# A change to a kernel

A Trainium2 kernel in raw Bass. Each change is traced through the code before it is run; then its result is given, and at the end why.

## The inputs

From the reference program:

~~~python
D_MODEL = 1024
BATCH = 1
SEQ = 512
DEPTH = 1
SB_HEADS = 8
SB_HEAD_DIM = 64
SB_WIDTH = SB_HEADS * SB_HEAD_DIM
SB_BLOCK = 128
GDN_HEADS = 4
GDN_HEAD_DIM = 128
GDN_WIDTH = GDN_HEADS * GDN_HEAD_DIM
GDN_CHUNK = 64
CONV_K = 4
EPS = 1e-6
SPLIT_SIZES = (3 * SB_WIDTH, SB_WIDTH, 3 * GDN_WIDTH, GDN_WIDTH, GDN_HEADS, GDN_HEADS, D_MODEL, D_MODEL)
N_IN = 3 * SB_WIDTH + SB_WIDTH + 3 * GDN_WIDTH + GDN_WIDTH + 2 * GDN_HEADS + 2 * D_MODEL
DIFF_HEADS = 4
DIFF_HEAD_DIM = 64
DIFF_WIDTH = DIFF_HEADS * 2 * DIFF_HEAD_DIM
FOX_HEADS = 8
FOX_HEAD_DIM = 64
FOX_WIDTH = FOX_HEADS * FOX_HEAD_DIM
MIX_WIDTH = DIFF_WIDTH + FOX_WIDTH
IN_COLS = 3 * DIFF_WIDTH + 3 * FOX_WIDTH + FOX_HEADS
D_FF = 4 * D_MODEL
N_BUCKETS = 32
MAX_DISTANCE = 128
Q_BLOCK = 128
NEG = -1e30
_drawn_inputs = setup_inputs
def setup_inputs(seed=0):
    out = dict(first_inputs(seed))
    for name, value in second_inputs(seed + 1).items():
        if name != "x":
            out[name + "_2"] = value
    return out
def setup_inputs(seed=0):
    import zlib
    import numpy as np
    out = dict(_drawn_inputs(seed))
    spreads = {}
    factors = {'b_f_2': 39.216, 'lam_q1_2': 26.158, 'lam_k1_2': 2.782, 'lam_q2_2': 8.0, 'lam_k2_2': 8.0}
    for name, (base, spread) in spreads.items():
        noise = np.random.default_rng([zlib.crc32(name.encode()), seed]).standard_normal(out[name].shape)
        drawn = base * np.exp(spread * noise) if base else spread * noise
        out[name] = __import__('jax').numpy.asarray(drawn.astype(out[name].dtype))
    for name, factor in factors.items():
        out[name] = (out[name] * factor).astype(out[name].dtype)
    return out
~~~

## The kernel

This version passes the check below. Parts that the changes do not touch are left out, as marked.

~~~python
import numpy as np
import concourse.bass as bass
from concourse import mybir
F32 = mybir.dt.float32
F32R = mybir.dt.float32r
BF16 = mybir.dt.bfloat16
ALU = mybir.AluOpType
ACT = mybir.ActivationFunctionType
AXX = mybir.AxisListType.X
P = 128
T, D = 512, 1024
NT, KT = T // P, D // P
KB = 1024
# ... lines 14 to 22 left out
def tile_bank(r, tile):
    return FIRST_BANKS[r][tile] if tile < 4 else tile % 2
SLABS_A = 0
SLABS_MERGE = 32
SLABS_BRANCH = 48
SLABS_OUT = 56
SLABS_B = 64
SLABS_OUT2 = 88
SLABS_UP = 96
# ... lines 32 to 38 stand in the diff
def bucket(dist, n_buckets=32, max_distance=128):
    exact = n_buckets // 2
    d = np.maximum(dist, 1).astype(np.float32)
# ... lines 42 to 62 left out
class Memory:
    def __init__(self, nc):
# ... lines 65 to 67 left out
        def at(name, address, shape, dt=F32):
            return nc.alloc_sbuf_tensor_at(name, shape, dt, offset=address, align_bytes=4).ap()
        self.hT = at("hT", cursor, [P, 2, KT, T], F32R)
# ... lines 71 to 86 left out
        r4 = cursor + (self.ring_at - cursor) % 512
# ... lines 88 to 113 left out
        self.banks = [nc.alloc_psum_tensor(f"bank{b}", [P, T], F32).ap() for b in range(8)]
        self.stage = at("stage", r4, [P, P])
        self.lam_v = [at(f"lam{n}", r4 + 1024 + 256 * n, [P, 64]) for n in range(4)]
        self.scr = at("norm_scratch", r4 + 2 * KB, [P, NT, D])
# ... lines 118 to 141 left out
        raw_a = off[0]
# ... lines 143 to 149 left out
        sums = off[0] + 7 * 2 * KB
        self.sbuf = [take(f"s{n}", [P, T]) for n in range(10)]
        self.stick_wT = (at("stick_wT0", sums, [P, 8, P]), at("stick_wT1", r4, [P, 32, P]))
        self.raw_tiles = [self.cin[:, n, 3:3 + T] for n in range(3)] + [self.rawsb[:, n, :] for n in range(4)] + [self.rawg]
        self.sig_gd = at("sig_gd", raw_a, [P, 8, T])
# ... lines 155 to 161 stand in the diff
        off[0] += 8 * KB
        self.rawb = take("rawb", [P, 6, T])
        self.cum = take("cum", [P, 4, T])
# ... lines 165 to 171 left out
        self.fox_v = at("fox_v", self.consts_at + 6 * 512, [P, T])
        self.qk_b = [take(f"qk{n}", [P, 2, T], F32R) for n in range(4)]
        self.bbuf = [take(f"b{n}", [P, T]) for n in range(8)]
# ... lines 175 to 179 left out
        self.scr4 = at("norm_scratch4", base + 12 * KB, [P, NT, D])
    def slab_k8(self, s):
        return self.ring[:, s].rearrange("p two (k n) -> p two k n", k=8)
    def slab_k2(self, s):
        return self.ring[:, s].rearrange("p two (k n) -> p two k n", k=2)
STICK_UNITS = ((0, 1), (2,), (3,))
# ... lines 186 to 191 stand in the diff
    return 4 * (t_ % 2) if h == 0 else 16 * (t_ % 2) + 4 * i
def stick_parts(u):
    at = 0
    for t_ in STICK_UNITS[u]:
        yield t_, at, at + (t_ + 1) * P
        at += (t_ + 1) * P
class Signals:
    def __init__(self, nc):
        one = nc.alloc_semaphore
        def four(name):
            return [one(f"{name}{n}") for n in range(4)]
        def two(name):
            return [one(f"{name}{n}") for n in range(2)]
        self.filled, self.slab_hi, self.slab_lo, self.slab_done = four("filled"), four("slab_hi"), four("slab_lo"), four("slab_done")
        self.x_in, self.rows_in, self.wab_in, self.mats_in, self.small_in = four("x_in"), one("rows_in"), one("wab_in"), one("mats_in"), one("small_in")
        self.skew_out, self.skew_in, self.x_again, self.post_in, self.forget_in = (
            one("skew_out"), one("skew_in"), one("x_again"), one("post_in"), one("forget_in"))
        self.memsets, self.cols_T, self.cols = one("memsets"), one("cols_T"), one("cols")
        self.n_sq, self.n_rstd, self.n_scaled = one("n_sq"), one("n_rstd"), one("n_scaled")
        self.n_T, self.hT_hi, self.hT_lo = one("n_T"), one("hT_hi"), one("hT_lo")
        self.small_dve, self.small_act, self.small_pe = one("small_dve"), one("small_act"), one("small_pe")
        self.w_zero = one("w_zero")
        self.tile_a = two("tile_a")
        self.delta_ps = one("delta_ps")
        self.decay_in, self.decay_exp, self.decay_diff = one("decay_in"), one("decay_exp"), one("decay_diff")
        self.g_out = one("g_out")
        self.conv = one("conv")
        self.q_sig, self.k_sig, self.v_sig, self.g_sig, self.sbg_sig = one("q_sig"), one("k_sig"), one("v_sig"), one("g_sig"), one("sbg_sig")
        self.q_dve, self.k_dve, self.v_dve, self.g_dve, self.sbg_dve = one("q_dve"), one("k_dve"), one("v_dve"), one("g_dve"), one("sbg_dve")
        self.q_sq, self.k_norm, self.k_gate = one("q_sq"), one("k_norm"), one("k_gate")
        self.gram_set, self.bk_kd, self.qg = one("gram_set"), one("bk_kd"), one("qg")
        self.diag, self.steps = one("diag"), one("steps")
        self.inv, self.lev_c, self.lev_ps, self.lev_y, self.lev_zero = one("inv"), one("lev_c"), one("lev_ps"), one("lev_y"), one("lev_zero")
        self.state_ps, self.state, self.w_set = one("state_ps"), one("state"), one("w_set")
        self.o_sum, self.o_dve, self.o_act, self.ogd_lo = one("o_sum"), one("o_dve"), one("o_act"), one("ogd_lo")
        self.sb_qk, self.sb_T, self.sb_v = one("sb_qk"), one("sb_T"), one("sb_v")
        self.sb_z, self.sb_wT, self.sb_av = two("sb_z"), two("sb_wT"), two("sb_av")
        self.sb_act, self.sb_w, self.sb_l, self.sb_x = two("sb_act"), two("sb_w"), two("sb_l"), two("sb_x")
        self.osb_dve, self.osb_hi = one("osb_dve"), one("osb_hi")
        self.mg_sig, self.mg_min = one("mg_sig"), one("mg_min")
        self.branch, self.br_hi = one("branch"), one("br_hi")
# ... lines 233 to 242 stand in the diff
        self.out = one("out_stored")
def v4(x):
    return x.rearrange("p (c f) -> p c f", c=4)
# ... lines 246 to 249 left out
def chunk(x, c):
    return x[:, c * P:(c + 1) * P]
def by_level(x, l):
    return x.rearrange("p (cb two w) -> p cb two w", two=2, w=1 << l)
def sync_program(nc, t, out, m, s):
    sp = nc.sync
    w1, w2 = t["w_in"], t["w_in_2"]
    def rows_of_x(j):
        sp.dma_start(m.x1[:, j, :], t["x"][0, j * P:(j + 1) * P, :]).then_inc(s.x_in[j], 16)
    def begin(n):
        if n >= 4:
            sp.wait_ge(s.slab_lo[n % 4], n // 4)
# ... lines 262 to 265 left out
    def tall(n, low, high, c0, high_k0):
        begin(n)
        sp.dma_start(raw_k8(n)[:, 0:4, :], columns(low, c0, 0)).then_inc(s.filled[n % 4], 16)
        sp.dma_start(raw_k8(n)[:, 4:8, :], columns(high, c0, high_k0)).then_inc(s.filled[n % 4], 16)
    def wide(n, w, k0, c0):
        begin(n)
        rows = w[0].rearrange("(k p) n -> p k n", p=P)
        slot = m.raw_ring[:, n % 4, :].rearrange("p (k n) -> p k n", k=2)
        for j in range(2):
            sp.dma_start(slot[:, j, :], rows[:, k0 + j, c0:c0 + 512]).then_inc(s.filled[n % 4], 16)
# ... lines 276 to 311 left out
    for n in range(8):
# ... lines 313 to 318 left out
        if n == 5:
            for q in range(4):
                sp.wait_ge(s.slab_done[q], (SLABS_BRANCH + 4 + q) // 4 + 1)
# ... lines 322 to 327 left out
    def sums_for(i):
        if i == 0:
            sp.wait_ge(s.cum_out, 16)
        if i > 1:
            sp.wait_ge(s.f_dve[0], 16 * (i - 2) + 13)
# ... lines 333 to 344 stand in the diff
            sums_for(2)
    for n in range(8):
        half, kk = divmod(n, 4)
        wide(SLABS_OUT2 + n, t["w_out_2"], 2 * kk if half else OUT2_K[kk], half * 512)
# ... lines 349 to 360 left out
    sp.wait_ge(s.out, 16 * 2 * NT)
def tensor_program(nc, m, s):
    pe = nc.tensor
    banks, mat = m.banks, m.mat
    ident = mat["ident"]
    class Tall:
        def __init__(self, slab, tiles, bank_free, done=0):
            self.slab, self.tiles, self.bank_free, self.at = slab, tiles, bank_free, 24 * done
        def to(self, end):
            while self.at < end:
                tile, term = divmod(self.at, 24)
                k, part = divmod(term, 3)
                n, bank = self.slab + tile, banks[tile % 2]
                if term == 0:
                    pe.wait_ge(s.slab_lo[n % 4], n // 4 + 1)
                    self.bank_free(tile)
                a, b = PARTS[part]
                p = pe.matmul(bank, m.slab_k8(n % 4)[:, a, k, :], m.hT[:, b, k, :], start=term == 0, stop=term == 23)
                if term == 23:
                    p.then_inc(s.slab_done[n % 4], 1)
                self.at += 1
        def rest(self):
            self.to(24 * self.tiles)
    def norm_transposes(scr, r, half):
        pe.wait_ge(s.n_scaled, 4 * r + 2 * half + 2)
        if half:
            pe.wait_ge(s.hT_lo, 16 * r + 8)
        for k in range(KT):
            o = banks[NORM_BANKS[r][half][k // 2]][:, HALF * (k % 2):HALF * (k % 2) + HALF]
            for j in range(2):
                p = pe.transpose(chunk(o, j), scr[:, 2 * half + j, k * P:(k + 1) * P], ident)
            if k % 2:
                p.then_inc(s.n_T, 1)
    def half_first(r, slab):
        f = slice(HALF, 2 * HALF)
        n, bank = slab, banks[tile_bank(r, 0)]
        for k in range(KT):
            pe.wait_ge(s.hT_hi, 16 * r + 8 + k + 1)
            for a in range(2):
                pe.matmul(bank[:, f], m.slab_k8(n % 4)[:, a, k, :], m.hT[:, 0, k, f], start=k == 0 and a == 0, stop=False)
        for k in range(KT):
            pe.wait_ge(s.hT_lo, 16 * r + 8 + k + 1)
            p = pe.matmul(bank[:, f], m.slab_k8(n % 4)[:, 0, k, :], m.hT[:, 1, k, f], start=False, stop=k == KT - 1)
        p.then_inc(s.slab_done[n % 4], 1)
    def half_tiles(r, slab, half, tiles=(0, 1, 2, 3)):
        f = slice(HALF * half, HALF * half + HALF)
        for tile in tiles:
            n, bank = slab + tile, banks[tile_bank(r, tile)]
            if half == 0:
                pe.wait_ge(s.slab_lo[n % 4], n // 4 + 1)
            for k in range(KT):
                if tile == 0:
                    pe.wait_ge(s.hT_lo, 16 * r + 8 * half + max(k + 1, 2))
                for part, (a, b) in enumerate(PARTS):
# ... lines 415 to 420 stand in the diff
                p = pe.matmul(acc[0:64, :], w[:, k, :], m.hT[:, b, k, :], start=k == 0 and b == 0, stop=k == KT - 1 and b == 1)
        return p
    def narrow_rows(sums, acc):
        for j in range(NT):
# ... lines 425 to 428 left out
    for _ in range(14):
        pe.matmul(banks[3], zeros[:, 0:P], zeros, start=True, stop=True)
    pe.wait_ge(s.rows_in, 16 * 6)
    pe.transpose(banks[2][:, 0:73], m.stage[0:73, :], ident[0:73, 0:73]).then_inc(s.cols_T, 1)
# ... lines 433 to 438 left out
    def tile_a_free(first):
        def wait(tile):
            if (first + tile) // 2:
                pe.wait_ge(s.tile_a[tile % 2], (first + tile) // 2)
        return wait
    tiles = Tall(SLABS_A, 8, tile_a_free(0), 4)
# ... lines 445 to 465 left out
    def delta_gate_rows():
        pe.wait_ge(s.cols, 2)
        pe.transpose(banks[4][0:16, 0:P], m.gcum.rearrange("p h c -> p (h c)"), ident).then_inc(s.cols_T, 1)
# ... lines 469 to 537 left out
        pe.matmul(chunk(banks[7], c), S, chunk(qg, c), start=True, stop=False)
# ... lines 539 to 549 left out
    qc, kc, vn, La, Lb, pa, pb, _, _, sgate = m.sbuf
# ... lines 551 to 559 left out
    def stick_z(i, u):
        for h in range(2):
            hp = slice(64 * h, 64 * h + 64)
# ... lines 563 to 577 left out
    def stick_av(i, pair):
# ... lines 579 to 583 left out
        for j in range(3, 2 - top, -1):
            for h in range(2):
                hp, v0 = slice(64 * h, 64 * h + 64), j * P + 64 * h
                low, high = stick_place(i, h, top - 1) + j - 4 + top, stick_place(i, h, top) + j - 3 + top
                if j > 3 - top:
                    o, weights = banks[4][hp, (top - 1) * P:(top + 1) * P], m.stick_wT[h][:, low:high + 1:high - low, :]
                else:
                    o, weights = banks[4][hp, top * P:(top + 1) * P], m.stick_wT[h][:, high, :]
# ... lines 592 to 596 left out
        tiles = Tall(SLABS_A + 8 * (i + 1), 8, tile_a_free(8 * (i + 1)))
# ... lines 598 to 662 left out
    tiles = Tall(SLABS_MERGE, 16, merge_free)
# ... lines 664 to 718 left out
    for c in range(8):
        n = SLABS_BRANCH + c
        ba, bb = banks[2 - 2 * (c % 2)], banks[3 - 2 * (c % 2)]
        pe.wait_ge(s.slab_lo[n % 4], n // 4 + 1)
# ... lines 723 to 726 left out
        for bank, src, k0 in ((ba, m.osb, 0), (bb, m.ogd, 4)):
# ... lines 728 to 730 left out
        p.then_inc(s.slab_done[n % 4], 1)
    def half_slab(n, src, kk, half_banks, rows, first, last, order=(0, 1, 2, 3), ready=lambda j: None):
# ... lines 733 to 740 left out
    def half_by_tokens(slab, src, half_banks, scr, r):
        for pair in range(2):
            for q in range(4):
                n = slab + q
                w = m.slab_k2(n % 4)
                if pair == 0:
                    pe.wait_ge(s.slab_lo[n % 4], n // 4 + 1)
# ... lines 748 to 756 left out
                if pair == 1:
                    p.then_inc(s.slab_done[n % 4], 1)
    def next_halves(slab, scr, r):
        half_tiles(r, slab, 0)
        norm_transposes(scr, r, 1)
        half_first(r, slab)
        half_tiles(r, slab, 1, (1, 2, 3))
    for q in range(4):
        n = SLABS_OUT + q
        pe.wait_ge(s.slab_lo[n % 4], n // 4 + 1)
        pe.wait_ge(s.branch, 4 * (8 if q == 3 else 6))
        for p in half_slab(n, m.merged, 2 * q, (4, 5, 6, 7), (0, 1), q == 0, q == 3):
# ... lines 769 to 788 stand in the diff
        if j < 3:
            pe.matmul(banks[7][0:8, (j + 1) * P:T].rearrange("p (c f) -> p c f", f=P), m.fl[:, j, :],
                      mat["ones"].unsqueeze(1).broadcast_to([P, 3 - j, P]), start=False, stop=False, skip_group_check=True)
# ... lines 792 to 825 stand in the diff
                p = pe.matmul(banks[pair[n][part]][:, 0:w], qd[hp, a, t_ * P:w], kd2[hp, b, 0:w], start=k == 0, stop=k == 2)
                if k == 2:
                    p.then_inc(s.d_ps[n], 1)
    def diff_z(i, n, r, part, pair):
        t_ = DIFF_T[n][r]
# ... lines 831 to 839 stand in the diff
            p = pe.matmul(banks[pair[n][part]][:, 0:w], qd[hp, a, t_ * P:w], kd2[hp, b, 0:w], start=k == 0, stop=k == 2)
        p.then_inc(s.d_ps[n], 1)
    def diff_rows_T(i, n, r, pair):
        t_ = DIFF_T[n][r]
        pe.wait_ge(s.d_w[n], 10 * i + 5 * r + 5)
        for c in range(t_ + 1):
            p = pe.transpose(chunk(banks[pair[n][0]], c), chunk(diff_rows[2 * n], c), ident)
        p.then_inc(s.d_ps[n], 1)
    def diff_av(i, n, r, pair):
# ... lines 849 to 855 stand in the diff
        for c in range(4):
            p = pe.transpose(chunk(banks[bank], c), chunk(od, c), ident)
        p.then_inc(s.d_mT, 1)
# ... lines 859 to 866 stand in the diff
        for k, (a, b) in enumerate(PARTS):
            for h in range(2):
                hp = slice(64 * h, 64 * h + 64)
                pe.matmul(banks[6 + h][:, 0:w], qf[hp, a, t_ * P:w], kf[hp, b, 0:w], start=k == 0, stop=k == 2)
        for h in range(2):
            pe.matmul(banks[6 + h][:, t_ * P:w], m.ident_b, m.causal_b, start=False, stop=True, skip_group_check=True).then_inc(s.f_ps[h], 1)
    def fox_rows_T(i, h, t_):
        pe.wait_ge(s.f_dve[h], 16 * i + 4 * t_ + 4)
        for c in range(t_ + 1):
            p = pe.transpose(chunk(banks[6 + h], t_ - c if h else c), chunk(fox_rows[h], c), ident)
        p.then_inc(s.f_ps[h], 1)
# ... lines 878 to 938 stand in the diff
    class HeadsOut:
        def __init__(self):
            self.at = 0
            pe.wait_ge(s.d_mix, 3)
            pe.wait_ge(s.f_mix, 3)
            self.steps = self.every()
        def copied(self, j):
            if j < 2:
                pe.wait_ge(s.tile_b[j], 12)
        def every(self):
            for q in range(4):
                n = SLABS_OUT2 + q
                pe.wait_ge(s.slab_lo[n % 4], n // 4 + 1)
                for p in half_slab(n, m.mix, OUT2_K[q], (0, 1, 2, 3), (0, 1) if q < 2 else (0,), q == 0, False, (2, 3, 0, 1), self.copied):
                    yield p
                if q < 2:
                    p.then_inc(s.slab_done[n % 4], 1)
        def to(self, end):
            while self.at < end:
                next(self.steps)
# ... lines 959 to 967 stand in the diff
    tiles.to(11)
    diff_z(i, 1, 0, 0, last_pairs)
    diff_z(i, 0, 0, 1, last_pairs)
    tiles.to(14)
    diff_z(i, 1, 0, 1, last_pairs)
# ... lines 973 to 1014 left out
    pe.wait_ge(s.f_mix, 4)
    for q in (2, 3):
# ... lines 1017 to 1019 left out
        p.then_inc(s.slab_done[n % 4], 1)
    half_by_tokens(SLABS_OUT2 + 4, m.mix, (4, 5, 6, 7), m.scr3, 2)
    next_halves(SLABS_UP, m.scr3, 2)
    for c in range(4, 32):
        n = SLABS_UP + c
        pe.wait_ge(s.slab_lo[n % 4], n // 4 + 1)
# ... lines 1026 to 1029 left out
        p.then_inc(s.slab_done[n % 4], 1)
    for half in range(2):
# ... lines 1032 to 1035 left out
        for c in range(16 - 4 * half):
# ... lines 1037 to 1040 left out
            pe.wait_ge(s.slab_lo[n % 4], n // 4 + 1)
# ... lines 1042 to 1046 left out
            p.then_inc(s.slab_done[n % 4], 1)
    for j, slabs in ((0, (0, 1)), (1, (0, 1)), (0, (2, 3)), (1, (2, 3)), (2, (0, 1, 2, 3)), (3, (0, 1, 2, 3))):
        for q in slabs:
# ... lines 1050 to 1052 left out
            if j == 0:
                pe.wait_ge(s.u_lo[q], 8)
                pe.wait_ge(s.slab_lo[n % 4], n // 4 + 1)
# ... lines 1056 to 1060 left out
def scalar_program(nc, t, m, s):
    act = nc.scalar
    banks = m.banks
    def split(n):
        q = n % 4
        act.wait_ge(s.filled[q], 32 * (n // 4 + 1))
        if n >= 4:
            act.wait_ge(s.slab_done[q], n // 4)
        act.copy(m.ring[:, q, 0, :], m.raw_ring[:, q, :]).then_inc(s.slab_hi[q], 1)
    def norm_squares(r, j, src, scr, col):
        act.activation(scr[:, j, :], src[:, j, :], ACT.Square, accum_out=m.stat[:, col + j:col + j + 1]).then_inc(s.n_sq, 1)
    def norm_high(r, half, weight, chunks=range(KT)):
        f = slice(HALF * half, HALF * half + HALF)
        for k in chunks:
            src = banks[NORM_BANKS[r][half][k // 2]][:, HALF * (k % 2):HALF * (k % 2) + HALF]
            act.wait_ge(s.n_T, 8 * r + 4 * half + k // 2 + 1)
            act.activation(m.hT[:, 0, k, f], src, ACT.Copy, scale=weight[:, k:k + 1]).then_inc(s.hT_hi, 1)
# ... lines 1078 to 1114 left out
    def tile_a(g, early=False):
        n, b = g % 8, g % 2
        slab = SLABS_A + g
# ... lines 1118 to 1158 left out
    def delta_k_norm(i):
        ks = m.k_stat
# ... lines 1161 to 1211 left out
    def delta_out(i, slab=None):
# ... lines 1213 to 1218 left out
        act.activation(tmp, banks[5], ACT.Ln, bias=m.eps_q, scale=1.0 / P).then_inc(s.o_act, 1)
# ... lines 1220 to 1224 left out
    qc, kc, vn, La, Lb, pa, pb, _, _, sgate = m.sbuf
# ... lines 1226 to 1298 left out
    def merge_tile(n):
        slab = SLABS_MERGE + n
# ... lines 1301 to 1303 left out
        act.wait_ge(s.slab_done[slab % 4], slab // 4 + 1)
        if n == 4:
            act.wait_ge(s.steps, 120)
# ... lines 1307 to 1352 left out
    for c in range(8):
        split(SLABS_BRANCH + c + 2)
        act.wait_ge(s.branch, 4 * c + 3)
        act.copy(m.merged[:, 0, c, :], m.mtmp[:, c % 2, 0, :]).then_inc(s.br_hi, 1)
    def row_squares(r, j, half, bank, scr):
        f = slice(512 * half, 512 * half + 512)
        act.activation(scr[:, j, f], banks[bank], ACT.Square, accum_out=m.stat[:, 8 + 3 * j + half:9 + 3 * j + half]).then_inc(s.r_sq[half], 1)
    def norm_scale(r, j, scr):
        act.wait_ge(s.n_rstd, 2 * (4 * r + j + 1))
        act.activation(scr[:, j, :], m.x1[:, j, :], ACT.Copy, scale=m.stat[:, 4 + j:5 + j]).then_inc(s.n_scaled, 1)
    def residual(r, slab, lo_banks, hi_banks, scr, split_next, weight):
        act.wait_ge(s.slab_done[(slab - 1) % 4], (slab - 1) // 4 + 1)
# ... lines 1365 to 1381 left out
        act.wait_ge(s.slab_done[(slab + 3) % 4], (slab + 3) // 4 + 1)
        row_squares(r, 3, 1, hi_banks[3], scr)
        split(split_next + 3)
        for j in range(2, NT):
            act.wait_ge(s.row_added, 8 * r + 2 * j + 2)
            norm_squares(r + 1, j, m.x1, scr, 4)
        norm_high(r + 1, 1, weight)
    for n in range(SLABS_OUT + 2, SLABS_OUT + 8):
        split(n)
# ... lines 1391 to 1428 stand in the diff
            act.wait_ge(s.d_mT, i)
# ... lines 1430 to 1447 stand in the diff
        st = m.stat[:, 8 * n + 2 * part:8 * n + 2 * part + 2]
        act.wait_ge(s.d_max[n], 8 * i + 4 * r + 2 * part + 2)
        act.activation(sc, sc, ACT.Exp, bias=st[:, 0:1], accum_out=st[:, 1:2]).then_inc(s.d_act[n], 1)
    def diff_p(i, n, r, bank):
        w = (DIFF_T[n][r] + 1) * P
        act.wait_ge(s.d_ps[n], 8 * i + 4 * r + 3)
        act.copy(diff_rows[2 * n][:, 0:w], banks[bank][:, 0:w]).then_inc(s.d_act[n], 1)
    def diff_square(i, n, r):
        t_ = DIFF_T[n][r]
        act.wait_ge(s.d_o[n], 2 * i + r + 1)
        act.activation(diff_rows[2 * n][:, 0:P], chunk(od, t_), ACT.Square, accum_out=m.stat[:, 24 + t_:25 + t_]).then_inc(s.d_act[n], 1)
    def diff_mix(i, bank):
        act.wait_ge(s.d_mT, i + 1)
        act.copy(m.mix[:, 0, i, :], banks[bank]).then_inc(s.d_mhi, 1)
# ... lines 1462 to 1466 left out
    def fox_p(i, h, t_):
# ... lines 1468 to 1470 left out
        act.copy(dst.rearrange("p c f -> p (c f)"), banks[6 + h][:, 0:w]).then_inc(s.f_act[h], 1)
    def fox_mix(i):
# ... lines 1473 to 1527 stand in the diff
    diff_exp(i, 0, 0, 0)
    diff_exp(i, 0, 0, 1)
# ... lines 1530 to 1563 left out
    act.wait_ge(s.f_mix, 4)
# ... lines 1565 to 1567 left out
    def split_u(c):
        q = c % 4
        if c >= 4:
            n = SLABS_DOWN + c - 4
            act.wait_ge(s.slab_done[n % 4], n // 4 + 1)
        k0 = 2 * (c % 16)
        act.copy(m.ring_u[:, q, 0, :], m.u[:, k0:k0 + 2, :].rearrange("p a b -> p (a b)")).then_inc(s.u_hi[q], 1)
    for c in range(32):
# ... lines 1576 to 1578 left out
        act.wait_ge(s.slab_done[n % 4], n // 4 + 1)
        act.activation(m.u[:, c, :], banks[tile_bank(2, c)], ACT.Relu).then_inc(s.relu[c % 2], 1)
# ... lines 1581 to 1596 left out
    for j in range(NT):
# ... lines 1598 to 1602 left out
        act.activation(st[:, 1:2], st[:, 1:2], ACT.Ln, scale=1.0 / D, bias=st[:, 2:3]).then_inc(s.r_rstd, 1)
        act.wait_ge(s.r_rstd, 2 * (8 + j) + 1)
        act.activation(st[:, 2:3], st[:, 1:2], ACT.Exp, scale=-0.5).then_inc(s.r_rstd, 1)
def vector_program(nc, t, m, s):
    dve = nc.vector
    banks, mat = m.banks, m.mat
    ident = mat["ident"]
    stat = m.stat
    def norm_scale(r, j, src, scr, col):
        dve.wait_ge(s.n_rstd, 2 * (4 * r + j + 1))
        dve.tensor_scalar(scr[:, j, :], src[:, j, :], stat[:, col + j:col + j + 1], None, ALU.mult).then_inc(s.n_scaled, 1)
    def norm_low(r, half, weight):
        f = slice(HALF * half, HALF * half + HALF)
        for k in range(KT):
            src = banks[NORM_BANKS[r][half][k // 2]][:, HALF * (k % 2):HALF * (k % 2) + HALF]
            dve.wait_ge(s.hT_hi, 16 * r + 8 * half + 2 * (k // 2) + 2)
            dve.scalar_tensor_tensor(m.hT[:, 1, k, f], src, weight[:, k:k + 1], m.hT[:, 0, k, f].bitcast(F32),
                                     ALU.mult, ALU.subtract).then_inc(s.hT_lo, 1)
# ... lines 1621 to 1637 left out
        at = 12 * i + 4 * n
# ... lines 1639 to 1659 left out
    dve.tensor_copy(m.ahead_b, mat["ahead"]).then_inc(s.small_dve, 1)
# ... lines 1661 to 1668 left out
    dve.tensor_scalar(m.late, mat["after"], NEG, None, ALU.mult)
# ... lines 1670 to 1689 left out
    dve.tensor_scalar(m.front, mat["after"], NEG, -NEG, ALU.mult, ALU.add)
# ... lines 1691 to 1712 left out
    def delta_keys(i):
        ks = m.k_stat
# ... lines 1715 to 1801 left out
    qc, kc, vn, La, Lb, pa, pb, _, _, sgate = m.sbuf
# ... lines 1803 to 1811 left out
        at = 3 * i + u
# ... lines 1813 to 1922 left out
    for c in range(8):
# ... lines 1924 to 1926 left out
        dve.wait_ge(s.slab_done[n % 4], n // 4 + 1)
# ... lines 1928 to 1940 left out
    def row_weight(r, j, half, bank, weight):
        dve.wait_ge(s.r_sq[half], 4 * r + j + 1)
        dve.tensor_tensor(banks[bank], banks[bank], weight[:, 512 * half:512 * half + 512], ALU.mult).then_inc(s.row_scaled, 1)
    def row_add(r, j, lo_bank, hi_bank):
# ... lines 1945 to 1947 left out
        for half, bank in enumerate((lo_bank, hi_bank)):
            f = slice(512 * half, 512 * half + 512)
            dve.scalar_tensor_tensor(m.x1[:, j, f], banks[bank], st[:, 2:3], m.x1[:, j, f], ALU.mult, ALU.add).then_inc(s.row_added, 1)
# ... lines 1951 to 1979 left out
    dve.wait_ge(s.small_act, 14)
    dve.scalar_tensor_tensor(m.fl, fz, 0.0, fe, ALU.min, ALU.subtract).then_inc(s.small_dve, 1)
# ... lines 1982 to 1989 stand in the diff
            dve.wait_ge(done, 4 * i + 2 * (n % 3) + 1)
            dve.scalar_tensor_tensor(dst[:, 1, :], m.rawb[:, n, :], scale, dst[:, 0, :].bitcast(F32), ALU.mult, ALU.subtract).then_inc(done, 1)
    def diff_max(i, n, r, part, bank):
        w = (DIFF_T[n][r] + 1) * P
        mx = stat[:, 8 * n + 2 * part:8 * n + 2 * part + 1]
        at = 8 * i + 4 * r + 2 * part
# ... lines 1996 to 2007 left out
        at = 10 * i + 5 * r
# ... lines 2009 to 2019 left out
    def diff_o(i, n, r, bank):
        dve.wait_ge(s.d_ps[n], 8 * i + 4 * r + 4)
        dve.tensor_copy(chunk(od, DIFF_T[n][r]), banks[bank][:, 0:P]).then_inc(s.d_o[n], 1)
    def diff_norm(i):
        dve.wait_ge(s.d_rstd, 2 * (i + 1))
        for t_ in range(NT):
            dve.scalar_tensor_tensor(chunk(od, t_), chunk(od, t_), stat[:, 24 + t_:25 + t_], m.sg_bc, ALU.mult, ALU.mult).then_inc(s.d_n, 1)
    def diff_mix(i, bank):
        dve.wait_ge(s.d_mhi, i + 1)
        dve.tensor_tensor(m.mix[:, 1, i, :], banks[bank], m.mix[:, 0, i, :].bitcast(F32), ALU.subtract).then_inc(s.d_mix, 1)
# ... lines 2030 to 2032 left out
        at = 16 * i + 4 * t_
# ... lines 2034 to 2048 left out
    def fox_mix(i):
        dve.wait_ge(s.f_mhi, i + 1)
        dve.tensor_tensor(m.mix[:, 1, 4 + i, :], banks[6], m.mix[:, 0, 4 + i, :].bitcast(F32), ALU.subtract).then_inc(s.f_mix, 1)
# ... lines 2052 to 2162 left out
def gpsimd_program(nc, m, s):
    pool = nc.gpsimd
    mat, stat = m.mat, m.stat
    def split(n):
        q = n % 4
        pool.wait_ge(s.slab_hi[q], n // 4 + 1)
        pool.tensor_tensor(m.ring[:, q, 1, :], m.raw_ring[:, q, :], m.ring[:, q, 0, :].bitcast(F32), ALU.subtract).then_inc(s.slab_lo[q], 1)
    def rstd(dst, n, ready, value, done, before):
        w = dst.shape[1]
        pool.wait_ge(ready, value)
# ... lines 2173 to 2242 left out
    delta_level(i, 5)
    split(n + 4)
    delta_level(i, 6)
# ... lines 2246 to 2260 stand in the diff
    split(SLABS_OUT2 + 6)
    split(SLABS_OUT2 + 7)
    residual(1, SLABS_UP)
    for n in range(SLABS_UP + 4, SLABS_END):
        split(n)
    for j in range(NT):
        st = stat[:, 8 + 3 * j:11 + 3 * j]
        pool.wait_ge(s.r_sq[0], 8 + j + 1)
        pool.tensor_scalar(st[:, 2:3], st[:, 0:1], 1.0 / D, EPS, ALU.mult, ALU.add).then_inc(s.row_sum, 1)
# ... lines 2270 to 2297 left out
~~~

## The check

Each version is built for the chip and then run in the instruction-level simulator with its race detector on. The run must end, and the outputs must be finite and agree with the reference within bounds. A version can fail by a data race, a semaphore race, a deadlock, NaN or inf, wrong values, a read of memory that it has not written, or a refusal by the build. The simulator fills memory that was never written with NaN and refuses most reads of bytes that still belong to an earlier tile.

## Change 1, to the kernel above

~~~diff
--- before.py
+++ after.py
@@ -32,7 +32,9 @@
 SLABS_DOWN = 128
 SLABS_END = 160
 A_COLS = [2048, 2560, 3072, 0, 512, 1024, 1536, 3584]
-B_COLS = [0, 512, 1024, 1536, 2048, 2560]
+B_COLS = [0, 512, 1536, 2048]
+B_RAW = [0, 1, 3, 4]
+VALUES, FORGET_VALUES = 0, 8
 MERGE0 = 4104
 OUT2_K = (0, 4, 2, 6)
 PARTS = ((0, 0), (0, 1), (1, 0))
@@ -155,7 +157,8 @@
         self.merged = at("merged", raw_a + 16 * KB + 512, [P, 2, 8, T], F32R)
         self.mtmp = at("mtmp", raw_a + 48 * KB + 512, [P, 2, 2, T])
         self.post1 = at("post1", r4, [P, D])
-        self.scr2 = at("norm_scratch2", r4 + 12 * KB, [P, NT, D])
+        self.scr2 = at("norm_scratch2", raw_a + 48 * KB + 512, [P, NT, D])
+        self.v_rows = at("v_rows", r4 + 16 * KB, [P, 8, T])
         self.bias_w = at("bias_w", r4 + 32 * KB, [P, 4, T])
         off[0] = r4
         self.mix = take("mix", [P, 2, 8, T], F32R)
@@ -186,6 +189,8 @@
 STICK_COLS = (3 * P, 3 * P, 4 * P)
 def delta_done(i):
     return 5 + 4 * (i - 1) if i else 0
+def first_tile(i):
+    return 8 + 4 * i if i else 4
 def stick_place(i, h, t_):
     if t_ == 1:
         return stick_place(i, h, 0) + 1
@@ -233,10 +238,10 @@
         self.half_done, self.r_sq, self.r_rstd = one("half_done"), two("r_sq"), one("r_rstd")
         self.row_sum, self.row_scaled, self.row_added = one("row_sum"), one("row_scaled"), one("row_added")
         self.tile_b = two("tile_b")
-        self.d_qk, self.d_T, self.d_v = one("d_qk"), one("d_vT"), one("d_v")
+        self.d_qk, self.v_ps = one("d_qk"), one("v_ps")
         self.d_ps, self.d_act, self.d_max, self.d_w, self.d_o = two("d_ps"), two("d_act"), two("d_max"), two("d_w"), two("d_o")
         self.d_rstd, self.d_n, self.d_mT, self.d_mhi, self.d_mix = one("d_rstd"), one("d_n"), one("d_mT"), one("d_mhi"), one("d_mix")
-        self.f_qk, self.f_vT, self.f_v = one("f_qk"), one("f_vT"), one("f_v")
+        self.f_qk = one("f_qk")
         self.cum_out, self.f_c, self.f_ps, self.f_dve, self.f_act = one("cum_out"), two("f_c"), two("f_ps"), two("f_dve"), two("f_act")
         self.f_mhi, self.f_mix = one("f_mhi"), one("f_mix")
         self.relu, self.u_sq, self.u_hi, self.u_lo = two("relu"), one("u_sq"), four("u_hi"), four("u_lo")
@@ -333,12 +338,15 @@
             sp.wait_ge(s.f_dve[1], 16 * (i - 2) + 13)
         sp.dma_start(m.cum[:, 2 * (i % 2):2 * (i % 2) + 2, :], m.cums[2 * i:2 * i + 2, :].partition_broadcast(P)).then_inc(s.f_c[i % 2], 16)
     for n in range(24):
-        i, c = divmod(n, 6)
-        tall(SLABS_B + n, w2, w2, B_COLS[c] + i * P, 4)
-        if n == 10:
+        if n // 4 in (VALUES // 4, FORGET_VALUES // 4):
+            wide(SLABS_B + n, w2, 2 * (n % 4), 1024 if n < 4 else 2560)
+        else:
+            i = 0 if n < 8 else n // 4 - 2
+            tall(SLABS_B + n, w2, w2, B_COLS[n % 4] + i * P, 4)
+        if n == 12:
             sp.wait_ge(s.small_dve, 29)
             sp.dma_start(m.cums, m.cumT).then_inc(s.cum_out, 16)
-        if n == 11:
+        if n == 13:
             sums_for(0)
             sums_for(1)
         if n == 20:
@@ -415,6 +423,38 @@
                     p = pe.matmul(bank[:, f], m.slab_k8(n % 4)[:, a, k, :], m.hT[:, b, k, f], start=k == 0 and part == 0, stop=k == 7 and part == 2)
             if half == 1:
                 p.then_inc(s.slab_done[n % 4], 1)
+    def value_products(bank, slab, j, ks, parts, first, last, ready=lambda k: None, release=False):
+        for k in ks:
+            n = slab + k // 2
+            pe.wait_ge(s.slab_lo[n % 4], n // 4 + 1)
+            ready(k)
+            for a, b in parts:
+                p = pe.matmul(bank, m.hT[:, b, k, j * P:(j + 1) * P], m.slab_k2(n % 4)[:, a, k % 2, :],
+                              start=first and k == 0 and (a, b) == parts[0], stop=last and k == KT - 1 and (a, b) == parts[-1])
+                yield p
+            if release and k % 2:
+                p.then_inc(s.slab_done[n % 4], 1)
+    def first_values(slab, scr):
+        def low(at):
+            def wait(k):
+                pe.wait_ge(s.hT_lo, at + max(k + 1, 2))
+            return wait
+        def high(k):
+            pe.wait_ge(s.hT_hi, 24 + k + 1)
+        bank = [banks[tile_bank(1, j)] for j in range(4)]
+        for _ in value_products(bank[0], slab, 0, range(KT), PARTS, True, True, low(16)):
+            pass
+        for p in value_products(bank[1], slab, 1, range(KT), PARTS, True, True):
+            pass
+        p.then_inc(s.v_ps, 2)
+        norm_transposes(scr, 1, 1)
+        for _ in value_products(bank[2], slab, 2, range(KT), ((0, 0), (1, 0)), True, False, high):
+            pass
+        for p in value_products(bank[2], slab, 2, range(KT), ((0, 1),), False, True, low(24)):
+            pass
+        p.then_inc(s.v_ps, 1)
+        for _ in value_products(bank[3], slab, 3, range(KT), PARTS, True, True, release=True):
+            pass
     def narrow(w, acc):
         for k in range(KT):
             for b in range(2):
@@ -769,20 +809,41 @@
             pass
         p.then_inc(s.slab_done[n % 4], 1)
     half_by_tokens(SLABS_OUT + 4, m.merged, (0, 1, 2, 3), m.scr2, 1)
-    next_halves(SLABS_B, m.scr2, 1)
+    first_values(SLABS_B, m.scr2)
     def tile_b_free(first):
         def wait(tile):
-            if (first + tile) // 2:
-                pe.wait_ge(s.tile_b[tile % 2], (first + tile) // 2)
+            pe.wait_ge(s.tile_b[tile % 2], (first + tile) // 2)
         return wait
-    tiles = Tall(SLABS_B, 6, tile_b_free(0), 4)
-    tiles.to(98)
+    class ValuesAhead:
+        def __init__(self):
+            self.at, self.tall = 0, Tall(SLABS_B + 12, 4, tile_b_free(12))
+            self.steps = self.every()
+        def every(self):
+            free = tile_b_free(FORGET_VALUES)
+            for j in range(NT):
+                free(j)
+                for p in value_products(banks[j % 2], SLABS_B + FORGET_VALUES, j, range(KT), PARTS, True, True, release=j == NT - 1):
+                    yield p
+                if j < NT - 1:
+                    p.then_inc(s.v_ps, 1)
+        def to(self, end):
+            while self.at < min(end, 24 * NT):
+                next(self.steps)
+                self.at += 1
+            if end >= 24 * NT:
+                for _ in self.steps:
+                    pass
+                self.tall.to(end - 24 * NT)
+        def rest(self):
+            self.to(48 * NT)
+    tiles = Tall(SLABS_B + 4, 4, tile_b_free(4))
+    tiles.to(16)
     pe.wait_ge(s.small_dve, 24)
     narrow(m.wf_s, banks[2]).then_inc(s.small_pe, 1)
-    tiles.to(111)
+    tiles.to(32)
     pe.wait_ge(s.small_dve, 26)
     narrow_rows(m.f_sums, banks[6]).then_inc(s.small_pe, 1)
-    tiles.to(138)
+    tiles.to(60)
     pe.wait_ge(s.small_dve, 28)
     for j in range(NT):
         p = pe.matmul(banks[7][0:8, j * P:(j + 1) * P], m.fl[:, j, :], mat["upper"], start=j == 0, stop=j == 3, skip_group_check=True)
@@ -792,34 +853,24 @@
     p.then_inc(s.small_pe, 1)
     tiles.rest()
     qd, kd2, qf, kf = m.qk_b
-    vd, od, *diff_rows = m.bbuf[:6]
-    vf, fox_rows = m.fox_v, m.bbuf[6:]
+    od, diff_rows = m.bbuf[1], m.bbuf[2:6]
+    fox_rows = m.bbuf[6:]
     DIFF_T = ((3, 0), (2, 1))
     pairs = ((2, 3), (4, 5))
     last_pairs = ((4, 4), (5, 5))
-    def diff_v_rows(i, pair):
+    def diff_bank_free(i):
         if i:
             pe.wait_ge(s.d_mix, i)
         else:
             pe.wait_ge(s.small_dve, 29)
-        pe.wait_ge(s.tile_b[0], 3 * i + 2)
-        for c in range(4):
-            p = pe.transpose(chunk(banks[pair[0][0]], c), m.rawb[:, 2, c * P:(c + 1) * P], ident)
-        p.then_inc(s.d_T, 1)
-    def fox_v_rows(i):
-        if i:
-            pe.wait_ge(s.f_mix, i)
-        pe.wait_ge(s.tile_b[1], 3 * i + 3)
-        for c in range(4):
-            p = pe.transpose(chunk(banks[6], c), m.rawb[:, 5, c * P:(c + 1) * P], ident)
-        p.then_inc(s.f_vT, 1)
     def diff_z_pair(i, n, r, pair):
         t_ = DIFF_T[n][r]
         w = (t_ + 1) * P
         pe.wait_ge(s.d_qk, 4 * i + 4)
-        pe.wait_ge(s.d_v, i + 1)
         if r:
             pe.wait_ge(s.d_o[n], 2 * i + 1)
+        else:
+            diff_bank_free(i)
         for k, (a, b) in enumerate(PARTS):
             for part in range(2):
                 hp = slice(64 * part, 64 * part + 64)
@@ -831,9 +882,10 @@
         w, hp = (t_ + 1) * P, slice(64 * part, 64 * part + 64)
         if part == 0:
             pe.wait_ge(s.d_qk, 4 * i + 4)
-            pe.wait_ge(s.d_v, i + 1)
             if r:
                 pe.wait_ge(s.d_o[n], 2 * i + 1)
+            else:
+                diff_bank_free(i)
         if pair[n][0] == pair[n][1] and part:
             pe.wait_ge(s.d_max[n], 8 * i + 4 * r + 1)
         for k, (a, b) in enumerate(PARTS):
@@ -849,7 +901,7 @@
         t_ = DIFF_T[n][r]
         pe.wait_ge(s.d_act[n], 8 * i + 4 * r + 3)
         for c in range(t_ + 1):
-            p = pe.matmul(banks[pair[n][1]][:, 0:P], chunk(diff_rows[2 * n], c), chunk(vd, c), start=c == 0, stop=c == t_)
+            p = pe.matmul(banks[pair[n][1]][:, 0:P], chunk(diff_rows[2 * n], c), chunk(m.v_rows[:, i, :], c), start=c == 0, stop=c == t_)
         p.then_inc(s.d_ps[n], 1)
     def diff_mix(i, bank):
         pe.wait_ge(s.d_n, 4 * (i + 1))
@@ -859,8 +911,8 @@
     def fox_z(i, t_):
         w = (t_ + 1) * P
         pe.wait_ge(s.f_qk, 4 * i + 4)
-        if t_ == 0:
-            pe.wait_ge(s.f_v, i + 1)
+        if t_ == 0 and i:
+            pe.wait_ge(s.f_mix, i)
         if 4 * i + t_:
             pe.wait_ge(s.f_act[0], 8 * i + 2 * t_)
             pe.wait_ge(s.f_act[1], 8 * i + 2 * t_)
@@ -878,61 +930,62 @@
     def fox_av(i):
         pe.wait_ge(s.f_act[0], 8 * (i + 1))
         pe.wait_ge(s.f_act[1], 8 * (i + 1))
+        if i == 0:
+            tile_b_free(FORGET_VALUES + NT)(0)
+            tile_b_free(FORGET_VALUES + NT)(1)
         for c in range(4):
             o = banks[6][:, c * P:T].rearrange("p (t f) -> p t f", f=P)
             for h in range(2):
                 hp, v0 = slice(64 * h, 64 * h + 64), c * P + 64 * h
                 weights = m.fox_wT[:, 0:4 - c, 4 - c, :][:, ::-1] if h else m.fox_wT[:, c:4, c, :]
-                p = pe.matmul(o[hp], vf[:, v0:v0 + 64], weights, start=c == 0, stop=c == 3, skip_group_check=True)
+                p = pe.matmul(o[hp], m.v_rows[:, 4 + i, v0:v0 + 64], weights, start=c == 0, stop=c == 3, skip_group_check=True)
                 if c == 3:
                     p.then_inc(s.f_ps[h], 1)
     for i in range(3):
-        tiles = Tall(SLABS_B + 6 * (i + 1), 6, tile_b_free(6 * (i + 1)))
-        tiles.to(1)
-        diff_v_rows(i, pairs)
-        tiles.to(16)
-        fox_v_rows(i)
-        tiles.to(19)
+        tiles = Tall(SLABS_B + first_tile(i + 1), 4, tile_b_free(first_tile(i + 1))) if i else ValuesAhead()
+        def upto(place):
+            tiles.to(place * 2 // 3 if i else place * 4 // 3)
+        upto(19)
         diff_z_pair(i, 1, 0, pairs)
         diff_z_pair(i, 0, 0, pairs)
         fox_z(i, 0)
-        tiles.to(31)
+        upto(31)
         fox_rows_T(i, 0, 0)
-        tiles.to(34)
+        upto(34)
         fox_rows_T(i, 1, 0)
-        tiles.to(51)
+        upto(51)
         diff_rows_T(i, 1, 0, pairs)
-        tiles.to(54)
+        upto(54)
         diff_rows_T(i, 0, 0, pairs)
         fox_z(i, 1)
-        tiles.to(58)
+        upto(58)
         diff_av(i, 1, 0, pairs)
-        tiles.to(63)
+        upto(63)
         diff_av(i, 0, 0, pairs)
         fox_rows_T(i, 1, 1)
         fox_rows_T(i, 0, 1)
-        tiles.to(64)
-        tiles.to(69)
+        upto(64)
+        upto(69)
         diff_z_pair(i, 1, 1, pairs)
         diff_z_pair(i, 0, 1, pairs)
         fox_z(i, 2)
-        tiles.to(86)
+        upto(86)
         fox_rows_T(i, 0, 2)
-        tiles.to(91)
+        upto(91)
         fox_rows_T(i, 1, 2)
-        tiles.to(97)
-        tiles.to(102)
+        upto(97)
+        upto(102)
         fox_z(i, 3)
-        tiles.to(109)
+        upto(109)
         diff_rows_T(i, 1, 1, pairs)
         diff_rows_T(i, 0, 1, pairs)
-        tiles.to(116)
+        upto(116)
         diff_av(i, 0, 1, pairs)
         fox_rows_T(i, 1, 3)
         diff_av(i, 1, 1, pairs)
-        tiles.to(122)
+        upto(122)
         fox_rows_T(i, 0, 3)
-        tiles.to(128)
+        upto(128)
         fox_av(i)
         diff_mix(i, 4)
         tiles.rest()
@@ -959,9 +1012,6 @@
                 self.at += 1
     i = 3
     tiles = HeadsOut()
-    tiles.to(1)
-    diff_v_rows(i, last_pairs)
-    fox_v_rows(i)
     tiles.to(10)
     diff_z(i, 0, 0, 0, last_pairs)
     fox_z(i, 0)
@@ -1391,38 +1441,52 @@
     act.wait_ge(s.post_in, 16)
     residual(0, SLABS_OUT + 4, (4, 5, 6, 7), (0, 1, 2, 3), m.scr2, SLABS_B, m.aprew_col)
     def tile_b(g):
-        n, b, i = g % 6, g % 2, g // 6
+        n, b, i = B_RAW[g % 4], g % 2, max(g // 4 - 2, 0)
         slab = SLABS_B + g
-        if g > 1:
+        if g not in (7, 8, 9):
             split(slab + 2)
+        if g == 7:
+            for ahead in range(2, 5):
+                split(slab + ahead)
         act.wait_ge(s.slab_done[slab % 4], slab // 4 + 1)
         if i:
             if n in (0, 1):
                 act.wait_ge(s.d_qk, 4 * (i - 1) + 2 * n + 2)
-            elif n == 2:
-                act.wait_ge(s.d_T, i)
-            elif n in (3, 4):
+            else:
                 act.wait_ge(s.f_qk, 4 * (i - 1) + 2 * (n - 2))
-            else:
-                act.wait_ge(s.f_vT, i)
         act.copy(m.rawb[:, n, :], banks[tile_bank(1, g)]).then_inc(s.tile_b[b], 1)
+    def values_b(first, j):
+        h0, last = (4, SLABS_B + FORGET_VALUES) if first else (0, SLABS_B)
+        if j == 3:
+            if not first:
+                split(last + 4)
+                split(last + 5)
+            act.wait_ge(s.slab_done[3], last // 4 + 1)
+        else:
+            act.wait_ge(s.v_ps, (3 if first else 0) + j + 1)
+        bank = banks[tile_bank(1, first + j)].rearrange("p (h f) -> p h f", h=4)
+        act.copy(m.v_rows[:, h0:h0 + 4, j * P:(j + 1) * P], bank).then_inc(s.tile_b[j % 2], 1)
     act.wait_ge(s.hT_lo, 32)
     act.dma_start(m.wf.rearrange("p (k n) -> p k n", k=8), t["w_in_2"][0].rearrange("(k p) n -> p k n", p=P)[:, :, 3072:3080]).then_inc(s.forget_in, 16)
     act.dma_start(m.sg_bc, t["subln_g_2"][0].partition_broadcast(P)).then_inc(s.forget_in, 16)
+    values_b(VALUES, 0)
+    values_b(VALUES, 1)
     act.wait_ge(s.forget_in, 32)
     act.wait_ge(s.w_zero, 3)
     act.copy(m.wf_s[:, :, 0:8], m.wf.rearrange("p (k n) -> p k n", k=8)).then_inc(s.small_act, 1)
-    for g in range(4):
-        tile_b(g)
+    values_b(VALUES, 2)
+    values_b(VALUES, 3)
+    tile_b(4)
+    tile_b(5)
     fe = m.stat[:, 32:64].rearrange("p (t h) -> p t h", t=4)
     fz = m.stat[:, 0:32].rearrange("p (t h) -> p t h", t=4)
-    tile_b(4)
     act.wait_ge(s.small_dve, 27)
     log_of_sigmoid(fe, fz, s.small_act, 11)
-    tile_b(5)
+    tile_b(6)
+    tile_b(7)
     qd, kd2, qf, kf = m.qk_b
-    vd, od, *diff_rows = m.bbuf[:6]
-    vf, fox_rows = m.fox_v, m.bbuf[6:]
+    od, diff_rows = m.bbuf[1], m.bbuf[2:6]
+    fox_rows = m.bbuf[6:]
     DIFF_T = ((3, 0), (2, 1))
     def heads_high(i):
         if i:
@@ -1430,18 +1494,12 @@
             act.wait_ge(s.f_ps[0], 9 * i)
             act.wait_ge(s.f_ps[1], 9 * i)
         for n, dst, ready, value, scale, done in (
-                (0, qd, s.tile_b[0], 3 * i + 1, 64 ** -0.5, s.d_qk), (3, qf, s.tile_b[1], 3 * i + 2, 64 ** -0.5, s.f_qk),
-                (1, kd2, s.tile_b[1], 3 * i + 1, 1.0, s.d_qk), (4, kf, s.tile_b[0], 3 * i + 3, 1.0, s.f_qk)):
+                (0, qd, s.tile_b[0], first_tile(i) // 2 + 1, 64 ** -0.5, s.d_qk), (3, qf, s.tile_b[0], first_tile(i) // 2 + 2, 64 ** -0.5, s.f_qk),
+                (1, kd2, s.tile_b[1], first_tile(i) // 2 + 1, 1.0, s.d_qk), (4, kf, s.tile_b[1], first_tile(i) // 2 + 2, 1.0, s.f_qk)):
             act.wait_ge(ready, value)
             if n % 3:
                 act.wait_ge(done, 4 * i + 2)
             act.activation(dst[:, 0, :], m.rawb[:, n, :], ACT.Copy, scale=scale).then_inc(done, 1)
-    def diff_v(i, bank):
-        act.wait_ge(s.d_T, i + 1)
-        act.copy(vd, banks[bank]).then_inc(s.d_v, 1)
-    def fox_v(i):
-        act.wait_ge(s.f_vT, i + 1)
-        act.copy(vf, banks[6]).then_inc(s.f_v, 1)
     def diff_exp(i, n, r, part):
         w = (DIFF_T[n][r] + 1) * P
         sc = diff_rows[2 * n + part][:, 0:w]
@@ -1473,55 +1531,67 @@
         act.wait_ge(s.f_ps[0], 9 * (i + 1))
         act.wait_ge(s.f_ps[1], 9 * (i + 1))
         act.copy(m.mix[:, 0, 4 + i, :], banks[6]).then_inc(s.f_mhi, 1)
+    def ahead(i, tile):
+        if i == 0:
+            values_b(FORGET_VALUES, tile)
+    def copies(i, tile):
+        tile_b(first_tile(i + 1) + tile)
     for i in range(3):
-        g = 6 * (i + 1)
-        diff_v(i, 2)
         heads_high(i)
-        fox_v(i)
+        ahead(i, 0)
         fox_exp(i, 0, 0)
         fox_exp(i, 1, 0)
-        tile_b(g)
         diff_exp(i, 1, 0, 0)
         fox_p(i, 0, 0)
         diff_exp(i, 0, 0, 0)
+        if i:
+            copies(i, 0)
+        ahead(i, 1)
         diff_exp(i, 1, 0, 1)
         diff_exp(i, 0, 0, 1)
         fox_p(i, 1, 0)
+        ahead(i, 2)
         diff_p(i, 0, 0, 2)
         diff_p(i, 1, 0, 4)
         fox_exp(i, 0, 1)
         fox_exp(i, 1, 1)
-        tile_b(g + 1)
+        if i:
+            copies(i, 1)
+        else:
+            split(SLABS_B + FORGET_VALUES + 4)
         diff_square(i, 1, 0)
         fox_p(i, 1, 1)
         diff_square(i, 0, 0)
         fox_p(i, 0, 1)
-        tile_b(g + 2)
+        if i == 0:
+            split(SLABS_B + FORGET_VALUES + 5)
         fox_exp(i, 1, 2)
         fox_exp(i, 0, 2)
         diff_exp(i, 1, 1, 0)
         diff_exp(i, 0, 1, 0)
         diff_exp(i, 1, 1, 1)
         diff_exp(i, 0, 1, 1)
+        ahead(i, 3)
         fox_p(i, 1, 2)
         fox_p(i, 0, 2)
-        tile_b(g + 3)
+        copies(i, 2 if i else 0)
         fox_exp(i, 1, 3)
         fox_exp(i, 0, 3)
+        if i == 0:
+            copies(i, 1)
         diff_p(i, 0, 1, 2)
         diff_p(i, 1, 1, 4)
         diff_square(i, 0, 1)
         diff_square(i, 1, 1)
         fox_p(i, 1, 3)
         fox_p(i, 0, 3)
-        tile_b(g + 4)
+        if i == 0:
+            copies(i, 2)
         fox_mix(i)
         diff_mix(i, 4)
-        tile_b(g + 5)
+        copies(i, 3)
     i = 3
     heads_high(i)
-    diff_v(i, 4)
-    fox_v(i)
     fox_exp(i, 0, 0)
     diff_exp(i, 1, 0, 0)
     fox_exp(i, 1, 0)
@@ -1982,8 +2052,8 @@
     dve.wait_ge(s.small_pe, 6)
     dve.tensor_scalar(m.cumT, banks[7][0:8, :], -1.0, None, ALU.mult).then_inc(s.small_dve, 1)
     qd, kd2, qf, kf = m.qk_b
-    vd, od, *diff_rows = m.bbuf[:6]
-    vf, fox_rows = m.fox_v, m.bbuf[6:]
+    od, diff_rows = m.bbuf[1], m.bbuf[2:6]
+    fox_rows = m.bbuf[6:]
     DIFF_T = ((3, 0), (2, 1))
     def heads_qk(i):
         for n, dst, scale, done in ((0, qd, 64 ** -0.5, s.d_qk), (3, qf, 64 ** -0.5, s.f_qk), (1, kd2, 1.0, s.d_qk), (4, kf, 1.0, s.f_qk)):
@@ -2246,15 +2316,14 @@
     for n in range(SLABS_MERGE + 7, SLABS_OUT + 8):
         split(n)
     residual(0, SLABS_B)
-    for n in range(SLABS_B + 4, SLABS_B + 8):
+    for n in range(SLABS_B + 4, SLABS_B + 14):
         split(n)
     for i in range(3):
-        n = SLABS_B + 6 * i + 8
-        for q in range(4):
+        n = SLABS_B + 4 * i + 14
+        for q in range(3):
             split(n + q)
         diff_rstd(i)
-        split(n + 4)
-        split(n + 5)
+        split(n + 3)
     for n in range(SLABS_OUT2 + 2, SLABS_OUT2 + 6):
         split(n)
     diff_rstd(3)
~~~

### Trace

1. The diff in order.
 - B_COLS falls to four; B_RAW, VALUES=0, FORGET_VALUES=8 are new.
 - scr2 moves to raw_a+48K+512; v_rows (16 KiB) appears at r4+16K.
 - first_tile(i) is 4, 12, 16, 20.
 - Semaphores d_T, d_v, f_vT, f_v go; v_ps comes.
 - sync: slabs 64–67 and 72–75 become wide value slabs; the cum points move to n=12 and 13.
 - tensor: value_products, first_values, ValuesAhead; the transposes of V go; `upto` scales the tile places.
 - scalar: tile_b renumbered, values_b new, order in the i loop changed.
 - vector: only names. gpsimd: split order.

2. Columns and tiles. n=4..7 gives i=0, n=12 gives i=1, n=20 gives i=3, with `B_COLS[n % 4]` = 0, 512, 1536, 2048. Wide slabs take columns 1024 or 2560, which are the two V blocks. `slab_k2(n % 4)[:, a, k % 2, :]` is 512 wide, matching `wide`. Column bookkeeping agrees.

3. Is v_rows laid out as its readers expect? values_b copies the bank of token block j, viewed (h f), to `v_rows[:, h0:h0 + 4, j*P:(j+1)*P]`; diff_av reads `chunk(m.v_rows[:, i, :], c)`, which is tokens c by 128 features of head i. fox_av takes 64 columns at c*P+64h of row 4+i. Both fit.

4. Does v_rows collide with mix? mix takes 32 KiB from r4, so `mix[:, 1, i, :]` lies exactly on `v_rows[:, i, :]`. The vector write of it waits d_mhi i+1, which follows d_mT i+1, issued on PE after diff_av of head i. For fox rows f_mhi follows f_ps 9*(i+1), signalled by fox_av(i). The Trainium skill states that matmuls complete in program order, so the reads have ended. v_rows ends at r4+32K where bias_w starts. Some other occupants of scr2's new range stand in left-out lines.

5. v_ps: first_values adds 2 then 1; ValuesAhead adds 1 for j=0,1,2, reaching 6. values_b waits 1, 2, 3, then 4, 5, 6; j=3 waits slab_done[3] ≥ 17 and ≥ 19, slabs 67 and 75. Consistent. The only producer is PE, so no race shows.

6. Removed waits. diff_v_rows held `d_mix, i` or `small_dve, 29`; diff_bank_free now holds them in diff_z_pair and diff_z at r=0. fox_v_rows held `f_mix, i`, now in fox_z at t_=0. At i=0 the two diff_z_pair calls precede fox_z on PE, so the small_dve 29 wait covers banks 6 and 7 as well. The v_rows writes are covered by tile_b: tile 4 needs tile_b[0] ≥ 2, tile 5 needs tile_b[1] ≥ 2, fox_av(0) needs 6 of each.

7. heads_high at i=0 waits tile_b ≥ 3 and 4: parity 0 counts values 0, 2, tile 4, tile 6, so right. At i=1 it waits 7 and 8: values 8 and 10 make 6, tile 12 makes 7. HeadsOut's 12 is (8+16)/2. Right.

8. Does i=0 run through? `place * 4 // 3`: upto(51)=68, upto(54)=72, upto(58)=77, upto(63)=84.
 - ahead(0,2) waits v_ps 6, j=2's last product at 72, reached after diff_rows_T(1), whose diff_exp calls precede on ACT.
 - split(76) waits slab 72 done, at step 78; PE reaches 84 after diff_av(1,0), which needs diff_p(1,0) issued earlier on ACT.
 - ahead(0,3) waits slab 75, step 96, inside upto(86)=114; fox_z(0,2) before it needs fox_p(·,1), issued earlier on ACT.
 - copies(0,0), tile 12, needs step 120; upto(91)=121, after ahead(0,3).
 - copies(0,1) needs 144; upto(109)=145. copies(0,2) needs 168; upto(128)=170.
 Head 0 closes.

9. Does i=1 run through? Now `place * 2 // 3` over a four-tile Tall from slab 80: tile ends are 24, 48, 72, 96. upto(34)=22, upto(51)=34, upto(58)=38, upto(63)=42, upto(64)=42, upto(69)=46, upto(86)=57.
 copies(1,0) is tile_b(16), waiting slab 80, step 24: reached in upto(51). What stands last before it on PE is fox_rows_T(1,0,0) and fox_rows_T(1,1,0), whose fox_exp calls precede on ACT. Passes.

10. copies(1,1): tile_b(17), slab = 81. `act.wait_ge(s.slab_done[slab % 4], slab // 4 + 1)` is slab_done[1] ≥ 21. Slot 1 gains one per slab, so slab 77 leaves it at 20 and only slab 81's term 23 makes 21, that is Tall.at = 48. On ACT the order is `fox_exp(i, 0, 1)`, `fox_exp(i, 1, 1)`, `copies(i, 1)`, `diff_square(i, 1, 0)`, `fox_p(i, 1, 1)`, `diff_square(i, 0, 0)`, `fox_p(i, 0, 1)`. So fox_p for t_=1 waits behind step 48.

11. Does PE reach 48 without that fox_p? After `upto(69)` at = 46: two matmuls of slab 81 are still unissued. Then come diff_z_pair twice and `fox_z(i, 2)`, and only then `upto(86)`. fox_z waits `s.f_act[0], 8 * i + 2 * t_` and the same for f_act[1]: 12 at i=1, t_=2. fox_av's `8 * (i + 1)` makes two increments per t_ per head; fox_p ends in `.then_inc(s.f_act[h], 1)`. Head 0's increments give 8; exp and p of t_=0 give 10; exp of t_=1 gives 11; 12 needs fox_p(1,·,1). That sits behind copies(1,1).

12. Can anything else break it? slab_done[1] for slab 81 comes only from PE's Tall; f_act only from ACT's queue. PE waits for ACT's fox_p, ACT waits for PE's matmuls 46 and 47. Each engine follows its own instruction stream, so neither passes its wait. In the earlier code the same place was at 69 of tiles ending at 48, so the copy was already free; scaling by 2/3 pulled 69 to 46 while the ACT copy kept its place. The cycle is real.

13. Pool, briefly: splits 4..13, then 14+4i to 17+4i, reach 89, and the next loop starts at OUT2+2 = 90. No gap.

14. Weighing: layout, v_ps and bank waits hold on the printed lines. The cycle between fox_z(1,2) and copies(1,1) does not depend on timing and comes in the second head pair, before any output. The forecast is a hang.

Verdict before the run: it deadlocks (chance of passing: 4 in 100).

### Result

The version deadlocked.

~~~text
DeadlockException: Deadlock detected!
simulate(): machine quiescent with 15 timeline(s) still parked — deadlock:
  Core 0: ACT waits for PE, PE waits for ACT.
  Core 0: ACT is stuck at I-8050 (EventSemaphore, just before kernel.py:1457): slab_done1 (Sem113) is 20 and must be >= 21. PE I-4154 (Matmult, kernel.py:386) would add 1, but comes 10 instructions after I-4144, where PE is stuck; 18 more instructions wo
~~~

## Trying a fix

Steps 10 to 12 found it. ACT's stop on slab_done1, 20 against 21, is `copies(1, 1)` waiting for slab 81; PE's stop at I-4144 fits `fox_z(1, 2)`, ten instructions before I-4154. The copy has to follow both `fox_p` calls of `t_` = 1.

~~~diff
--- before.py
+++ after.py
@@ -1556,7 +1556,5 @@
         fox_exp(i, 0, 1)
         fox_exp(i, 1, 1)
-        if i:
-            copies(i, 1)
-        else:
+        if i == 0:
             split(SLABS_B + FORGET_VALUES + 4)
         diff_square(i, 1, 0)
@@ -1566,4 +1564,6 @@
         if i == 0:
             split(SLABS_B + FORGET_VALUES + 5)
+        else:
+            copies(i, 1)
         fox_exp(i, 1, 2)
         fox_exp(i, 0, 2)
~~~

Both f_act counts reach 12 before ACT waits for slab 81, so PE passes `fox_z(1, 2)` and `upto(86)` = 57 covers step 48. `copies(i, 2)` needs 72, which `upto(109)` gives exactly, after `fox_z(i, 3)` has its `fox_p`. Slab 83's split and bank are needed only from step 72. Orders of splits and tile_b stay the same. What remains is a fault in the last head pair or in left-out lines that the hang hid. Chance of passing: 84 in 100.

The patched version passed the check.

The run confirms that all four passes of `i` now end and that the outputs agree; it was the simulator's run, and the patched version was not run on a chip. The patch cures the fault and keeps all that the change set out to do. For `i` of 1 and 2, `fox_exp(i, 1, 2)` and the later exponentials stand behind the wait for step 48, as they did before the patch. The places of `copies(i, 0)`, `copies(i, 2)` and `copies(i, 3)` need no mending.

## Why change 1 failed

The rule: where two engines wait for each other, a copy that awaits a step of the other engine has to stand behind every signal from its own instruction stream which that engine needs before it reaches the step. It comes from each engine following its own instruction stream. In the original kernel `tiles.to(51)` had passed step 48 well before `fox_z(i, 2)`, so the copy could stand before the `fox_p` calls of `t_` = 1. A chip would hang too: the Trainium skill names unsatisfiable semaphore waits as a cause of hangs.

The trace in hindsight. The forecast of the trace was right. Steps 10 and 11 decided it, and they hold. The first run confirms that head 0 passes and head 1 stops; the second, that no further fault that the check finds stood behind the cycle. Step 4 left some other occupants of scr2's new range to unprinted lines; the patched version keeps that placement, which settles the doubt for the simulator only.

To carry over. When a change rescales how far one engine's filler work runs between fixed points, recompute for each copy on the other engine whether the awaited step comes before the next instruction that needs signals queued behind that copy.
